# A change to a kernel

A Trainium2 kernel in Tile. Each change is traced through the code before it is run; then its result is given, and at the end why.

## The inputs

From the reference program:

~~~python
D_MODEL = 1024
BATCH = 1
SEQ = 1024
DEPTH = 1
DEC_BATCH = 1
DEC_SEQ = 64
PAST_LEN = 512
CHUNK = 64
D_HEAD = 64
H_FOX = (3 * D_MODEL // 8) // D_HEAD
H_SB = (3 * D_MODEL // 8) // D_HEAD
H_SGU = D_MODEL // D_HEAD - H_FOX - H_SB
W_FOX = H_FOX * D_HEAD
W_SB = H_SB * D_HEAD
W_SGU = H_SGU * D_HEAD
D_MIX = W_FOX + W_SGU + W_SB
D_IN = 3 * W_FOX + H_FOX + 2 * W_SGU + 3 * W_SB
SGU_CHUNK = 128
Q_BLOCK = 128
D_FF = 4 * D_MODEL
ALPHA = (2 * DEPTH) ** 0.25
BETA = (8 * DEPTH) ** -0.25
FORGET_BIAS = 2.0
LN_EPS = 1e-5
RMS_EPS = 1e-6
NEG_INF = -1e30
kernel_name = "hybrid_fox_sgu_stickbreak_stream_encoder"
_drawn_inputs = setup_inputs
def setup_inputs(seed: int = 0) -> dict:
    key = jax.random.key(seed)
    ks = jax.random.split(key, 24)
    nrm = lambda k, shape: jax.random.normal(k, shape, jnp.float32)
    return {
        "x_prompt": nrm(ks[0], (BATCH, SEQ, D_MODEL)),
        "x_sample": nrm(ks[1], (DEC_BATCH, DEC_SEQ, D_MODEL)),
        "cache_fox_k": nrm(ks[2], (DEPTH, DEC_BATCH, PAST_LEN, H_FOX, D_HEAD)),
        "cache_fox_v": nrm(ks[3], (DEPTH, DEC_BATCH, PAST_LEN, H_FOX, D_HEAD)),
        "cache_fox_logf": jax.nn.log_sigmoid(FORGET_BIAS + nrm(ks[4], (DEPTH, DEC_BATCH, PAST_LEN, H_FOX))),
        "cache_sb_k": nrm(ks[5], (DEPTH, DEC_BATCH, PAST_LEN, H_SB, D_HEAD)),
        "cache_sb_v": nrm(ks[6], (DEPTH, DEC_BATCH, PAST_LEN, H_SB, D_HEAD)),
        "w_in": nrm(ks[7], (DEPTH, D_MODEL, D_IN)) * D_MODEL ** -0.5,
        "b_f": FORGET_BIAS + 0.1 * nrm(ks[8], (DEPTH, H_FOX)),
        "g_v": 1.0 + 0.1 * nrm(ks[9], (DEPTH, W_SGU)),
        "b_v": 0.02 * nrm(ks[10], (DEPTH, W_SGU)),
        "w_s": nrm(ks[11], (DEPTH, H_SGU, SGU_CHUNK, SGU_CHUNK)) * SGU_CHUNK ** -0.5,
        "b_s": 1.0 + 0.1 * nrm(ks[12], (DEPTH, H_SGU, SGU_CHUNK)),
        "g_mix": 1.0 + 0.1 * nrm(ks[13], (DEPTH, D_MIX)),
        "w_out": nrm(ks[14], (DEPTH, D_MIX, D_MODEL)) * (D_MIX ** -0.5 * BETA),
        "ln1_g": 1.0 + 0.1 * nrm(ks[15], (DEPTH, D_MODEL)),
        "ln1_b": 0.02 * nrm(ks[16], (DEPTH, D_MODEL)),
        "w_up": nrm(ks[17], (DEPTH, D_MODEL, D_FF)) * D_MODEL ** -0.5,
        "w_down": nrm(ks[18], (DEPTH, D_FF, D_MODEL)) * (D_FF ** -0.5 * BETA),
        "ln2_g": 1.0 + 0.1 * nrm(ks[19], (DEPTH, D_MODEL)),
        "ln2_b": 0.02 * nrm(ks[20], (DEPTH, D_MODEL)),
    }
def setup_inputs(seed=0):
    import zlib
    import numpy as np
    out = dict(_drawn_inputs(seed))
    spreads = {}
    factors = {'cache_fox_logf': 5.011,
     'cache_sb_k': 3.608,
     'b_v': 2.739,
     'b_s': 5.44,
     'ln1_b': 2.751,
     'ln2_b': 2.955}
    for name, (base, spread) in spreads.items():
        noise = np.random.default_rng([zlib.crc32(name.encode()), seed]).standard_normal(out[name].shape)
        drawn = base * np.exp(spread * noise) if base else spread * noise
        out[name] = __import__('jax').numpy.asarray(drawn.astype(out[name].dtype))
    for name, factor in factors.items():
        out[name] = (out[name] * factor).astype(out[name].dtype)
    return out
~~~

## The kernel

This version passes the check below. Parts that the changes do not touch are left out, as marked.

~~~python
import math
from contextlib import ExitStack
import numpy as _np
import concourse.bass as bass
import concourse.tile as tile
from concourse import mybir
from concourse.bacc import Bacc
from concourse.bass_utils import run_bass_kernel_spmd
from concourse.masks import make_identity
F32 = mybir.dt.float32
F32R = mybir.dt.float32r
AF = mybir.ActivationFunctionType
ALU = mybir.AluOpType
AX = mybir.AxisListType
# ... lines 15 to 20 stand in the diff
TS = 64
TT = TP + TS
NB = TP // P
NT = NB + 1
PAST = 512
NPB = PAST // P
DH = 64
D_FF = 4096
ALPHA = 2.0 ** 0.25
LN_EPS = 1e-5
RMS_EPS = 1e-6
# ... lines 32 to 37 left out
def build(tc, a):
    nc = tc.nc
    es = ExitStack()
    with es:
        _build(nc, tc, a, es)
# ... lines 43 to 50 stand in the diff
    w_in = a["w_in"].rearrange("l d e -> (l d) e").rearrange("(k p) e -> p k e", p=P)
    w_out = a["w_out"].rearrange("l d e -> (l d) e").rearrange("(k p) e -> p k e", p=P)
    w_up = a["w_up"].rearrange("l d e -> (l d) e").rearrange("(k p) e -> p k e", p=P)
# ... lines 54 to 56 left out
    def xrows(t):
        return x_p[t * P:(t + 1) * P, :] if t < NB else x_s
    def bcast(row, n=P):
        return row.broadcast_to([n, row.shape[-1]])
    ident = cp.tile([P, P], F32, name="ident")
# ... lines 62 to 67 left out
    negh = cp.tile([P, 1], F32, name="negh")
# ... lines 69 to 71 left out
    lsum = cp.tile([P, NT, 6], F32, name="lsum")
    nc.gpsimd.memset(lsum, 1.0)
    o_dr = dr.tile([TT, D], F32, name="o_dr")
    u_dr = dr.tile([TT, 256], F32, name="u_dr")
    x1_dr = dr.tile([TT, D], F32, name="x1_dr")
    c_dr = dr.tile([6, TP + PAST + TS], F32, name="c_dr")
    def lo_sub(eng, out, src, hi):
# ... lines 79 to 87 stand in the diff
            nc.gpsimd.affine_select(m, m, pattern=[[-1, P]], compare_op=ALU.is_ge,
                                    fill=fill, base=base, channel_multiplier=1)
            r = cp.tile([P, P], F32R, name=name)
# ... lines 91 to 94 left out
        xT = [big.tile([P, 4, 2, TT], F32R, name=f"xT{i}", tag="xw") for i in range(2)]
        def x_load(t):
            xr = sp.tile([P, D], F32, name=f"xr{t}", tag="row", bufs=5)
            nc.sync.dma_start(xr[0:trows(t), :], xrows(t))
            return xr
        def x_trans(t, xr):
            n = trows(t)
            for g in range(2):
                pt = ps.tile([P, 4, P], F32, name=f"xtp{t}_{g}", tag="s", bufs=2)
# ... lines 104 to 106 left out
                hi = xT[g][:, :, 0, t * P:t * P + n]
                nc.scalar.activation(hi, pt[:, :, 0:n], AF.Copy)
                lo_sub(nc.vector, xT[g][:, :, 1, t * P:t * P + n], pt[:, :, 0:n], hi)
        def xh(k, h, c0, n):
            return xT[k // 4][:, k % 4, h, c0:c0 + n]
        def load_w(dst, c0, col, n):
            for g in range(2):
                hi = dst[:, 4 * g:4 * g + 4, 0, c0:c0 + n]
                lo = dst[:, 4 * g:4 * g + 4, 1, c0:c0 + n]
                rt = sp.tile([P, 4, 134], F32, name=f"raw{col}_{g}", tag="raw", bufs=2)
                raw = rt[:, :, 0:n]
# ... lines 118 to 128 stand in the diff
            for k in range(KT):
                for (hx, hw) in PASSES:
                    nc.tensor.matmul(out, xh(k, hx, t * P, n), wt[:, k, hw, n0:n1],
                                     start=(i == 0), stop=(i == 3 * KT - 1))
                    i += 1
# ... lines 134 to 140 stand in the diff
        def forget(fx):
            bf = sp.tile([P, 6], F32, name="bf")
            nc.sync.dma_start(bf, bcast(a["b_f"]))
            nc.vector.tensor_tensor(fx, fx, bf.unsqueeze(1).broadcast_to([P, NT, 6]), op=ALU.add)
            e = sp.tile([P, NT * 6], F32, name="f_e", tag="gl", bufs=3)
# ... lines 146 to 170 left out
            for gi, (srcs, off) in enumerate(((prompt, 0), (sample, TP))):
                m = len(srcs)
                L = sp.tile([6, NB, P], F32, name=f"cum{gi}", tag="row", bufs=5)
                tot = 0
                for g in range(0, m, 4):
                    pt = ps.tile([P, 4, P], F32, name=f"ftp{gi}_{g}", tag="s", bufs=2)
# ... lines 177 to 186 left out
                nc.vector.tensor_tensor_scan(Lf, rst.rearrange("p a b -> p (a b)")[:, 0:tot], Lf, 0.0,
                                             op0=ALU.mult, op1=ALU.add)
                car = sp.tile([6, NB], F32, name=f"car{gi}")
                nc.vector.tensor_tensor_scan(car[:, 0:m - 1], ones6.broadcast_to([6, m - 1]),
                                             L[:, 0:m - 1, P - 1:P].rearrange("p a b -> p (a b)"), 0.0,
                                             op0=ALU.mult, op1=ALU.add)
                for t in range(1, m):
                    w = min(P, tot - t * P)
# ... lines 195 to 201 stand in the diff
                for s in range(2):
                    dma_r(kpiece[s * DH:(s + 1) * DH, h, 0:n], khl[h * DH:(h + 1) * DH, s, 0:n])
        def kv_stage(st, tiles, kpiece, vpiece):
            j, wkv, nv = st["nm"], st["wkv"], st["nv"]
            kcol = st["hp"] * P
            kvs = []
            for i, t in enumerate(tiles):
                n = trows(t)
                if st["first"]:
# ... lines 211 to 217 stand in the diff
                    nc.vector.tensor_copy(fx[0:n, t, :], kv[0:n, 256:262])
                g = 0 if t < NB else 1
                r0 = t * P if t < NB else 0
                nc.sync.dma_start(flat(st["ok"][g])[r0:r0 + n, kcol:kcol + P], kv[0:n, 0:P])
                nc.sync.dma_start(flat(st["ov"][g])[r0:r0 + n, kcol:kcol + P], kv[0:n, P:2 * P])
                vs = kv[0:n, P:2 * P].rearrange("p (h c) -> p h c", h=2)
                vh = vpiece[0:n, i, :, 0:DH]
# ... lines 225 to 230 left out
                pk = ps.tile([P, 2 * P], F32, name=f"pk{j}_{tiles[0]}", tag="tr", bufs=1)
# ... lines 232 to 238 left out
        def q_stage(st, u):
            j, wq, scale = st["nm"], st["wq"], st["scale"]
            n = 256 if u < 3 else 320
            acc = ps.tile([P, 512], F32, name=f"q{j}_{u}", tag="acc", bufs=2)
            i = 0
            for k in range(KT):
                for (hx, hw) in PASSES:
                    nc.tensor.matmul(acc[:, 0:n], wq[:, k, hw, :], xh(k, hx, u * 256, n),
                                     start=(i == 0), stop=(i == 3 * KT - 1))
                    i += 1
# ... lines 249 to 259 stand in the diff
            if u == 3:
                for h in range(2):
                    for s in range(2):
                        dma_r(qsz[s * DH:(s + 1) * DH, h, :, h * DH:(h + 1) * DH],
                              qhl[h * DH:(h + 1) * DH, :, 256:320])
            st["qd"][u] = qd
            yield 0.109 * 8
        def softmax_rows(nm, chunks, cb, n, l_out):
            T = sp.tile([P, D], F32, name=f"T{nm}", tag="row", bufs=5)
# ... lines 269 to 277 left out
            s = sp.tile([P, D], F32, name=f"sg{nm}", tag="row", bufs=5)
            g = sp.tile([P, D], F32, name=f"sn{nm}", tag="row", bufs=5)
# ... lines 280 to 286 left out
        def qk_rows(nm, qd, h, half, nk, kp, msk):
            chunks = []
            for c0 in range(0, nk, 512):
                w = min(512, nk - c0)
                sps = ps.tile([P, 512], F32, name=f"S{nm}_{c0}", tag="s", bufs=2)
                for b0 in range(c0, c0 + w, 256):
                    n = min(256, nk - b0)
                    last = b0 + n == nk
# ... lines 295 to 301 left out
        def split_pt(pt, pth, n, rows=P):
            nc.scalar.activation(pth[0:rows, 0, 0:n], pt[0:rows, 0:n], AF.Copy)
            lo_sub(nc.vector, pth[0:rows, 1, 0:n], pt[0:rows, 0:n], pth[0:rows, 0, 0:n])
        class Unit:
# ... lines 306 to 321 left out
            def b_steps(self):
                st, u, h, rows = self.st, self.u, self.h, self.rows
                nm = f"{st['nm']}_{u}_{h}"
                o = ps.tile([P, 256], F32, name=f"o{nm}", tag="o", bufs=1)
                pths = {}
                def tr(m):
                    pt = ps.tile([P, 512], F32, name=f"pt{nm}_{m}", tag="pt", bufs=2)
                    blocks = [(2 * m, 0), (2 * m, 1)] + ([(2 * m + 1, 0)] if m < u else []) + [(2 * m + 1, 1)]
# ... lines 330 to 336 stand in the diff
                    pth, n = pths.pop(m)
                    v0, v1 = st["vp"][m][:, 0, h, :], st["vp"][m][:, 1, h, :]
                    o1 = o[:, 0:256] if m < u else o[:, P:256]
                    nc.tensor.matmul(o[:, 0:256], v0, pth[:, 0, 0:256], start=(m == 0), stop=False)
                    nc.tensor.matmul(o1, v1, pth[:, 0, 256:n], start=False, stop=False)
                    nc.tensor.matmul(o1, v1, pth[:, 1, 256:n], start=False, stop=False)
                    nc.tensor.matmul(o[:, 0:256], v0, pth[:, 1, 0:256], start=False, stop=(m == u))
                tr(0)
                yield 0.44
                for m in range(1, u + 1):
                    tr(m)
# ... lines 348 to 358 stand in the diff
                        nc.tensor.transpose(otp[:, half, :], osb[:, half * P:(half + 1) * P], ident)
                    nc.vector.tensor_reduce(ot[:, :, h * DH:(h + 1) * DH],
                                            otp.rearrange("p q (s c) -> p q c s", s=2), axis=AX.X, op=ALU.add)
                    if h == 1:
                        oc = st["ocol"]
                        nc.sync.dma_start(o_dr[u * 256:(u + 1) * 256, oc:oc + P].rearrange("(q p) c -> p q c", p=P), ot)
                c_list.append(c_step)
                yield 0.44
        c_list = []
        class Sample:
            def __init__(self, st):
                self.st = st
            def load(self):
                st = self.st
                nm, hp = st["nm"], st["hp"]
                self.kr = []
                self.vr = []
                for m in range(2):
# ... lines 377 to 390 stand in the diff
                        nc.tensor.transpose(pk[:, t * P:(t + 1) * P], self.kr[m][:, t, :], ident)
                    k_stack(pk, self.kc[m], 256, f"c{nm}_{m}")
                    for t in range(2):
                        vh, vl = self.vc[m][:, t, :, 0:DH], self.vc[m][:, t, :, DH:P]
                        vr = self.vr[m][:, t, :].rearrange("p (h c) -> p h c", h=2)
                        nc.gpsimd.tensor_copy(vh, vr)
                        lo_sub(nc.gpsimd, vl, vr, vh)
                    yield 0.22
            def a_steps(self):
                st = self.st
                nm, hp, kn = st["nm"], st["hp"], st["kn"]
                fox = st["fox"]
                msk = m_fox if fox else m_sb
                kc = self.kc
# ... lines 405 to 422 left out
                    cb = sp.tile([P, nk], F32, name=f"cbs{nm}", tag="row", bufs=5)
# ... lines 424 to 430 left out
                else:
                    self.row = stick_rows(nm + "s", ch, nk)
                yield 1.3
            def b_steps(self):
                st = self.st
                nm, vn, vc, row = st["nm"], st["vn"], self.vc, self.row
                nk = PAST + TS
                o = ps.tile([P, 256], F32, name=f"os{nm}", tag="o", bufs=1)
# ... lines 439 to 449 stand in the diff
                for kb in range(NPB):
                    for s in range(2):
                        nc.tensor.matmul(o, pth[:, s, kb * P:(kb + 1) * P], vc[kb // 2][:, kb % 2, :, :],
                                         start=(i == 0), stop=False)
# ... lines 454 to 460 stand in the diff
                                            axis=AX.X, op=ALU.add)
                oc = st["ocol"]
                nc.sync.dma_start(o_dr[TP:TT, oc:oc + P], ot[0:TS, 0, :])
                yield 1.1
        def gelu(out, src, n, w, nm):
            t1 = sp.tile([P, 256], F32, name=f"g1{nm}", tag="gl", bufs=3)
            nc.scalar.activation(t1[0:n, 0:w], src, AF.Square)
            nc.vector.scalar_tensor_tensor(t1[0:n, 0:w], t1[0:n, 0:w], 1.0 / GELU_C, src, op0=ALU.add, op1=ALU.mult)
            nc.scalar.activation(t1[0:n, 0:w], t1[0:n, 0:w], AF.Sigmoid, scale=GELU_S)
            nc.vector.tensor_tensor(out, t1[0:n, 0:w], src, op=ALU.mult)
        def sgu_load(col, nm):
            w = sp.tile([P, KT, 2, 262], F32R, name=nm, tag="wkv", bufs=1)
            load_w(w, 0, col, P)
# ... lines 474 to 480 stand in the diff
                nc.gpsimd.affine_select(wsr[:, g, :], wsr[:, g, :], pattern=[[-1, P]], compare_op=ALU.is_ge,
# ... lines 482 to 498 stand in the diff
                n, nn = trows(t), t % 4 + 1
                for g in range(4):
# ... lines 501 to 507 stand in the diff
                                         acc[0:n, 0:nn * DH].rearrange("p (q c) -> p q c", q=nn),
                                         AF.Identity, bias=bs[0:n, g:g + 1])
                    oc = 384 + g * DH
                    if t == NB:
                        nc.sync.dma_start(o_dr[TP:TT, oc:oc + DH], so[0:n, 0, :])
                    else:
                        nc.sync.dma_start(o_dr[(t - 3) * P:(t + 1) * P, oc:oc + DH].rearrange("(q p) c -> p q c", p=P), so)
            for t in range(NT):
                n = trows(t)
                q = t % 4
                if q == 0:
                    vh = sp.tile([P, 4, 256], F32R, name=f"vh{t}", tag="cbr", bufs=2)
                    vl = sp.tile([P, 4, 256], F32R, name=f"vl{t}", tag="cbr", bufs=2)
                acc = ps.tile([P, 512], F32, name=f"sgv{t}", tag="acc", bufs=2)
                yield from tok_mm(acc[0:n, 0:256], wv, t, 0, 256)
                v = sp.tile([P, 256], F32, name=f"sgvv{t}", tag="gl", bufs=3)
                gelu(v[0:n], acc[0:n, 0:256], n, 256, f"v{t}")
                st = sp.tile([P, 8], F32, name=f"sgst{t}", tag="st", bufs=3)
                nc.vector.bn_stats(st[0:n, 0:6], v[0:n])
                nc.vector.bn_aggr(st[0:n, 6:8], st[0:n, 0:6])
                nc.gpsimd.tensor_scalar(st[0:n, 0:1], st[0:n, 7:8], LN_EPS, None, op0=ALU.add)
                nc.gpsimd.tensor_tensor(st[0:n, 0:1], st[0:n, 0:1], negh[0:n], op=ALU.pow)
                nc.vector.tensor_scalar(v[0:n], v[0:n], st[0:n, 6:7], st[0:n, 0:1], op0=ALU.subtract, op1=ALU.mult)
                nc.gpsimd.tensor_tensor(v[0:n], v[0:n], gv[0:n], op=ALU.mult)
                nc.gpsimd.tensor_tensor(v[0:n], v[0:n], bv[0:n], op=ALU.add)
                if t == NB:
                    nc.sync.dma_start(a["s_sgu_v"].rearrange("l b t c -> (l b t) c"), v[0:n])
# ... lines 535 to 543 stand in the diff
                n = trows(t)
                acc = ps.tile([P, 512], F32, name=f"sgu{t}", tag="acc", bufs=2)
                yield from tok_mm(acc[0:n, 0:256], wu, t, 0, 256)
                u = sp.tile([P, 256], F32, name=f"sguu{t}", tag="gl", bufs=3)
                gelu(u[0:n], acc[0:n, 0:256], n, 256, f"u{t}")
                nc.sync.dma_start(u_dr[t * P:t * P + n, :], u[0:n])
                yield 0.109 * 8
        pairs = []
        for fox, hp in ((True, 2), (True, 1), (True, 0), (False, 0), (False, 1), (False, 2)):
            first = not pairs
            pre = "fox" if fox else "sb"
            pairs.append(dict(
                fox=fox, hp=hp, first=first, nm=pre + str(hp), nv=262 if first else 256,
                scale=-0.125 if fox else 0.125, qd={}, kp=[], vp=[],
# ... lines 558 to 561 left out
        def load_kv(st):
            st["wkv"] = sp.tile([P, KT, 2, 262], F32R, name=f"wkv{st['nm']}", tag="wkv", bufs=1)
            load_w(st["wkv"], 0, st["off"][1] + st["hp"] * P, P)
            load_w(st["wkv"], P, st["off"][2] + st["hp"] * P, P + (6 if st["first"] else 0))
        def load_q(st):
            st["wq"] = sp.tile([P, KT, 2, P], F32R, name=f"wq{st['nm']}", tag="wq", bufs=1)
            load_w(st["wq"], 0, st["off"][0] + st["hp"] * P, P)
# ... lines 569 to 581 stand in the diff
            yield from kv_stage(st, [NB], st["kn"], st["vn"])
        live = {"qd": 0, "kp": 0, "kn": 0}
        def slots(tag, n, cap):
            while live[tag] + n > cap:
# ... lines 586 to 592 left out
        def fill():
# ... lines 594 to 605 left out
            yield from q_some(5, (0, 1))
            yield from kv_all(5)
            done.add((5, "kv"))
# ... lines 609 to 614 stand in the diff
                for u in range(4):
                    for h in range(2):
                        seq.append((j, u, h, Unit(st, u, h)))
                seq.append((j, 4, 0, Sample(st)))
# ... lines 619 to 631 left out
                                cb = sp.tile([P, TP], F32, name=f"cb{st['nm']}_{hh}", tag="cbr", bufs=2)
# ... lines 633 to 691 left out
        while f_live or a_live:
# ... lines 693 to 719 left out
            elif f_live:
                try:
# ... lines 722 to 727 left out
                    n_f += 1
                    if x_next and n_f % 6 == 0:
                        xrs[x_next[0]] = x_load(x_next[0])
# ... lines 731 to 738 stand in the diff
        nc.vector.bn_stats(st[0:n, 6:12], y[0:n, 512:1024])
        nc.vector.bn_aggr(st[0:n, 12:14], st[0:n, 0:12].rearrange("p (a b) -> p a b", a=2))
        nc.gpsimd.tensor_scalar(st[0:n, 0:1], st[0:n, 13:14], LN_EPS, None, op0=ALU.add)
        nc.gpsimd.tensor_tensor(st[0:n, 0:1], st[0:n, 0:1], negh[0:n], op=ALU.pow)
# ... lines 743 to 908 stand in the diff
                    nc.sync.dma_start(dst, acc_of(t)[0:n, :])
_INS = ["x_prompt", "x_sample", "cache_fox_k", "cache_fox_v", "cache_fox_logf", "cache_sb_k", "cache_sb_v",
        "w_in", "b_f", "g_v", "b_v", "w_s", "b_s", "g_mix", "w_out", "ln1_g", "ln1_b", "w_up", "w_down",
        "ln2_g", "ln2_b"]
_OUTS = [("y_prompt", (1, TP, D)), ("y_sample", (1, TS, D)),
         ("p_fox_k", (1, 1, TP, 6, DH)), ("p_fox_v", (1, 1, TP, 6, DH)), ("p_fox_logf", (1, 1, TP, 6)),
         ("p_sb_k", (1, 1, TP, 6, DH)), ("p_sb_v", (1, 1, TP, 6, DH)),
         ("s_fox_k", (1, 1, TS, 6, DH)), ("s_fox_v", (1, 1, TS, 6, DH)), ("s_fox_logf", (1, 1, TS, 6)),
         ("s_sb_k", (1, 1, TS, 6, DH)), ("s_sb_v", (1, 1, TS, 6, DH)), ("s_sgu_v", (1, 1, TS, 256))]
def kernel(**inputs):
    arrays = {n: _np.ascontiguousarray(inputs[n]) for n in _INS}
    nc = Bacc("TRN2", target_bir_lowering=False, num_devices=1)
# ... lines 921 to 927 stand in the diff
    return tuple(r.results[0][n] for n, _ in _OUTS)
~~~

## The check

Each version is built for the chip and then run in the instruction-level simulator with its race detector on. The run must end, and the outputs must be finite and agree with the reference within bounds. A version can fail by a data race, a semaphore race, a deadlock, NaN or inf, wrong values, a read of memory that it has not written, or a refusal by the build. The simulator fills memory that was never written with NaN and refuses most reads of bytes that still belong to an earlier tile. Tile gives a tile its slot at its first write; tiles of one tag take their slots in the order in which the code first writes them, while other ready work may be reordered; a deadlock over slots is found when the kernel is built. The race detector takes semaphore waits and drains, with what follows from them, as order. Queue order serves between TensorE's matmuls and transposes, except in the row-tile case below; on another engine it does not order a compute instruction's write after an earlier compute instruction's read, whatever the distance. It also counts as data races, when nothing orders them, two engines on one PSUM bank and 32-partition quadrant, reads included; two matmuls from different row tiles of one tiling mode into one bank and quadrant; and two Pool instructions in which different Q7 cores both read or both write the same 16 partitions, the cores being counted from each operand's start partition. A wait on an engine's compute instruction covers its earlier compute instructions. Most reads of SBUF or PSUM bytes last written under another tensor's name are refused, padding included.

## Change 1, to the kernel above

~~~diff
--- before.py
+++ after.py
@@ -15,6 +15,7 @@
 PSUM = bass.MemoryType.PSUM
 DRAM = bass.MemoryType.DRAM
 P = 128
+PASSES = ((0, 0), (0, 1), (1, 0))
 D = 1024
 KT = D // P
 TP = 1024
@@ -43,8 +44,8 @@
 def _build(nc, tc, a, es):
     def trows(t):
         return P if t < NB else TS
-    cp = es.enter_context(tc.tile_pool(name="cp", bufs=1))
-    big = es.enter_context(tc.tile_pool(name="big", bufs=2))
+    cp = es.enter_context(tc.tile_pool(name="cp", bufs=1, side="left"))
+    big = es.enter_context(tc.tile_pool(name="big", bufs=2, side="left"))
     dr = es.enter_context(tc.tile_pool(name="dr", bufs=1, space=DRAM))
     x_p = a["x_prompt"].rearrange("b t d -> (b t) d")
     x_s = a["x_sample"].rearrange("b t d -> (b t) d")
@@ -79,9 +80,13 @@
         eng.tensor_tensor(out, src, hi.bitcast(F32), op=ALU.subtract)
     def dma_r(out, in_):
         nc.sync.dma_start(out.bitcast(F32), in_.bitcast(F32))
+    gmx = cp.tile([P, KT], F32, name="gmx")
+    nc.sync.dma_start(gmx, a["g_mix"].rearrange("l (k p) -> p (l k)", p=P))
+    ps = es.enter_context(tc.tile_pool(name="ps", bufs=2, space=PSUM))
+    p12 = ExitStack()
+    sp = p12.enter_context(tc.tile_pool(name="sp", bufs=1, side="left"))
     with ExitStack() as p1:
-        sp = p1.enter_context(tc.tile_pool(name="sp", bufs=1))
-        ps = p1.enter_context(tc.tile_pool(name="ps1", bufs=2, space=PSUM))
+        sa = p1.enter_context(tc.tile_pool(name="sa", bufs=1, side="right"))
         def mask(name, base, fill):
             m = sp.tile([P, P], F32, name=name + "_f", tag="gl", bufs=3)
             nc.gpsimd.memset(m, 0.0)
@@ -118,11 +123,15 @@
                 nc.sync.dma_start(raw, w_in[:, 4 * g:4 * g + 4, col:col + n])
                 nc.scalar.activation(hi, raw, AF.Copy)
                 lo_sub(nc.gpsimd, lo, raw, hi)
-        PASSES = ((0, 0), (0, 1), (1, 0))
         later = []
+        MIXLAG = 6
         def flush():
-            while later:
-                later.pop(0)()
+            now = list(later)
+            later.clear()
+            for fn in now:
+                fn()
+        def delay(n, fn):
+            later.append(fn if n == 0 else (lambda: delay(n - 1, fn)))
         def tok_mm(out, wt, t, n0, n1):
             n = trows(t)
             i = 0
@@ -134,7 +143,7 @@
                     if i % 8 == 0 and i < 24:
                         yield 0.109 * 8
                         flush()
-        qsz = sp.tile([P, 2, 2, P], F32R, name="qsz")
+        qsz = sa.tile([P, 2, 2, P], F32R, name="qsz")
         nc.vector.memset(qsz.bitcast(F32), 0.0)
         fx = sp.tile([P, NT, 6], F32, name="fx")
         nc.gpsimd.memset(fx, 0.0)
@@ -195,7 +204,7 @@
                     nc.vector.tensor_scalar(L[:, t, 0:w], L[:, t, 0:w], car[:, t - 1:t], None, op0=ALU.add)
                 nc.sync.dma_start(c_dr[:, off:off + tot], Lf)
         def k_stack(pk, kpiece, n, nm):
-            khl = sp.tile([P, 2, 320], F32R, name=f"khl{nm}", tag="hl", bufs=2)
+            khl = sa.tile([P, 2, 320], F32R, name=f"khl{nm}", tag="hl", bufs=2)
             nc.scalar.activation(khl[:, 0, 0:n], pk, AF.Copy)
             lo_sub(nc.vector, khl[:, 1, 0:n], pk, khl[:, 0, 0:n])
             for h in range(2):
@@ -211,7 +220,7 @@
                     x_trans(t, xrs[t])
                 acc = ps.tile([P, 512], F32, name=f"kv{j}_{t}", tag="acc", bufs=2)
                 yield from tok_mm(acc[0:n, 0:nv], wkv, t, 0, nv)
-                kv = sp.tile([P, 262], F32, name=f"kvs{j}_{t}", tag="kvs", bufs=2)
+                kv = sa.tile([P, 262], F32, name=f"kvs{j}_{t}", tag="kvs", bufs=2)
                 kvs.append(kv)
                 nc.scalar.activation(kv[0:n, 0:nv], acc[0:n, 0:nv], AF.Copy)
                 if nv > 256:
@@ -249,11 +258,11 @@
                     if i % 8 == 0 and i < 24:
                         yield 0.109 * 8
                         flush()
-            qhl = sp.tile([P, 2, 320], F32R, name=f"qhl{j}_{u}", tag="hl", bufs=2)
+            qhl = sa.tile([P, 2, 320], F32R, name=f"qhl{j}_{u}", tag="hl", bufs=2)
             nc.scalar.activation(qhl[:, 0, 0:n], acc[:, 0:n], AF.Copy, scale=scale)
             nc.vector.scalar_tensor_tensor(qhl[:, 1, 0:n], acc[:, 0:n], scale, qhl[:, 0, 0:n].bitcast(F32),
                                            op0=ALU.mult, op1=ALU.subtract)
-            qd = sp.tile([P, 2, 2, 256], F32R, name=f"qd{j}_{u}", tag="qd", bufs=2)
+            qd = sa.tile([P, 2, 2, 256], F32R, name=f"qd{j}_{u}", tag="qd", bufs=2)
             for h in range(2):
                 for s in range(2):
                     dma_r(qd[s * DH:(s + 1) * DH, h, :, :], qhl[h * DH:(h + 1) * DH, :, 0:256])
@@ -330,7 +339,7 @@
                     for bi, (kb, half) in enumerate(blocks):
                         nc.tensor.transpose(pt[:, bi * P:(bi + 1) * P], rows[half][:, kb * P:(kb + 1) * P], ident)
                     n = len(blocks) * P
-                    pth = sp.tile([P, 2, 512], F32R, name=f"pth{nm}_{m}", tag="pth", bufs=2)
+                    pth = sa.tile([P, 2, 512], F32R, name=f"pth{nm}_{m}", tag="pth", bufs=2)
                     split_pt(pt, pth, n)
                     pths[m] = (pth, n)
                 def av(m):
@@ -348,11 +357,11 @@
                     av(m - 1)
                     yield 0.88
                 av(u)
-                osb = sp.tile([P, 256], F32, name=f"osb{nm}", tag="osb", bufs=1)
+                osb = sa.tile([P, 256], F32, name=f"osb{nm}", tag="osb", bufs=1)
                 nc.scalar.activation(osb, o, AF.Copy)
                 def c_step():
                     if h == 0:
-                        st["ot"] = sp.tile([P, 2, P], F32, name=f"ot{nm}", tag="ot", bufs=1)
+                        st["ot"] = sa.tile([P, 2, P], F32, name=f"ot{nm}", tag="ot", bufs=1)
                     ot = st["ot"]
                     otp = ps.tile([P, 2, P], F32, name=f"otp{nm}", tag="tr", bufs=1)
                     for half in range(2):
@@ -377,14 +386,14 @@
                     r = slice(m * 256, (m + 1) * 256)
                     c = slice(hp * P, (hp + 1) * P)
                     for src, dst in ((st["ck"], self.kr), (st["cv"], self.vr)):
-                        raw = sp.tile([P, 2, P], F32, name=f"{src}{hp}_{m}", tag="ckv", bufs=4)
+                        raw = sa.tile([P, 2, P], F32, name=f"{src}{hp}_{m}", tag="ckv", bufs=4)
                         nc.sync.dma_start(raw, flat(src)[r, c].rearrange("(t p) c -> p t c", p=P))
                         dst.append(raw)
             def prep_steps(self):
                 st = self.st
                 nm = st["nm"]
-                self.kc = [sp.tile([P, 2, 256], F32R, name=f"kc_{nm}_{m}", tag="kp", bufs=9) for m in range(2)]
-                self.vc = [sp.tile([P, 2, 2, P], F32R, name=f"vc_{nm}_{m}", tag="vp", bufs=9) for m in range(2)]
+                self.kc = [sa.tile([P, 2, 256], F32R, name=f"kc_{nm}_{m}", tag="kp", bufs=9) for m in range(2)]
+                self.vc = [sa.tile([P, 2, 2, P], F32R, name=f"vc_{nm}_{m}", tag="vp", bufs=9) for m in range(2)]
                 for m in range(2):
                     pk = ps.tile([P, 256], F32, name=f"pkc{nm}_{m}", tag="tr", bufs=1)
                     for t in range(2):
@@ -439,11 +448,11 @@
                 pt = ps.tile([P, 512], F32, name=f"pts{nm}", tag="pt", bufs=2)
                 for kb in range(NPB):
                     nc.tensor.transpose(pt[:, kb * P:(kb + 1) * P], row[:, kb * P:(kb + 1) * P], ident)
-                pth = sp.tile([P, 2, 512], F32R, name=f"pths{nm}", tag="pth", bufs=2)
+                pth = sa.tile([P, 2, 512], F32R, name=f"pths{nm}", tag="pth", bufs=2)
                 split_pt(pt, pth, 512)
                 pn = ps.tile([P, 512], F32, name=f"ptn{nm}", tag="pt", bufs=2)
                 nc.tensor.transpose(pn[0:TS, 0:P], row[:, PAST:nk], ident)
-                ptn = sp.tile([P, 2, 512], F32R, name=f"ptnn{nm}", tag="pth", bufs=2)
+                ptn = sa.tile([P, 2, 512], F32R, name=f"ptnn{nm}", tag="pth", bufs=2)
                 split_pt(pn, ptn, P, TS)
                 yield 0.55
                 i = 0
@@ -454,7 +463,7 @@
                         i += 1
                 for s in range(2):
                     nc.tensor.matmul(o, ptn[0:TS, s, 0:P], vn[0:TS, 0, :, :], start=False, stop=(s == 1))
-                ot = sp.tile([P, 2, P], F32, name=f"ots{nm}", tag="ot", bufs=1)
+                ot = sa.tile([P, 2, P], F32, name=f"ots{nm}", tag="ot", bufs=1)
                 for h in range(2):
                     nc.vector.tensor_reduce(ot[0:TS, 0, h * DH:(h + 1) * DH],
                                             o[h * DH:(h + 1) * DH, h * P:(h + 1) * P].rearrange("p (s c) -> p c s", s=2),
@@ -474,7 +483,7 @@
             load_w(w, P, col + P, P)
             return w
         def sgu_v(wv):
-            wst = [sp.tile([P, 2, 2, P], F32R, name=f"wst{i}") for i in range(2)]
+            wst = sp.tile([P, 4, 2, P], F32R, name="wst", tag="wst")
             wsr = sp.tile([P, 4, P], F32, name="wsr", tag="cbr", bufs=2)
             nc.sync.dma_start(wsr, a["w_s"].rearrange("l g i j -> i (l g) j"))
             for g in range(4):
@@ -482,17 +491,16 @@
                                         fill=0.0, base=0, channel_multiplier=1)
             bs = sp.tile([P, 4], F32, name="bs")
             nc.sync.dma_start(bs, a["b_s"].rearrange("l g i -> i (l g)"))
-            gv = sp.tile([P, 256], F32, name="gv")
+            gvb = sp.tile([P, 2, 256], F32, name="gvb", tag="raw", bufs=2)
+            gv, bv = gvb[:, 0, :], gvb[:, 1, :]
             nc.sync.dma_start(gv, bcast(a["g_v"]))
-            bv = sp.tile([P, 256], F32, name="bv")
             nc.sync.dma_start(bv, bcast(a["b_v"]))
             def prep():
                 pt = ps.tile([P, 4, P], F32, name="wstp", tag="pt", bufs=2)
                 for g in range(4):
                     nc.tensor.transpose(pt[:, g, :], wsr[:, g, :], ident)
-                for i in range(2):
-                    nc.scalar.activation(wst[i][:, :, 0, :], pt[:, 2 * i:2 * i + 2, :], AF.Copy)
-                    lo_sub(nc.vector, wst[i][:, :, 1, :], pt[:, 2 * i:2 * i + 2, :], wst[i][:, :, 0, :])
+                nc.scalar.activation(wst[:, :, 0, :], pt, AF.Copy)
+                lo_sub(nc.vector, wst[:, :, 1, :], pt, wst[:, :, 0, :])
             later.append(prep)
             vh = vl = None
             def mix(t, vh, vl):
@@ -501,7 +509,7 @@
                     acc = ps.tile([P, 512], F32, name=f"sgm{t}_{g}", tag="acc", bufs=2)
                     for i, (hv, hw) in enumerate(PASSES):
                         nc.tensor.matmul(acc[0:n, 0:nn * DH].rearrange("p (q c) -> p q c", q=nn),
-                                         wst[g // 2][0:n, g % 2, hw, 0:n], (vh, vl)[hv][0:n, 0:nn, g * DH:(g + 1) * DH],
+                                         wst[0:n, g, hw, 0:n], (vh, vl)[hv][0:n, 0:nn, g * DH:(g + 1) * DH],
                                          start=(i == 0), stop=(i == 2))
                     so = sp.tile([P, 4, DH], F32, name=f"so{t}_{g}", tag="gl", bufs=3)
                     nc.scalar.activation(so[0:n, 0:nn, :],
@@ -535,9 +543,7 @@
                 nc.scalar.activation(vh[0:n, q, :], v[0:n], AF.Copy)
                 lo_sub(nc.gpsimd, vl[0:n, q, :], v[0:n], vh[0:n, q, :])
                 if t == NB or q == 3:
-                    def go(t=t, vh=vh, vl=vl):
-                        later.append(lambda: later.append(lambda: mix(t, vh, vl)))
-                    go()
+                    delay(MIXLAG, lambda t=t, vh=vh, vl=vl: mix(t, vh, vl))
                 yield 0.109 * 8
         def sgu_u(wu):
             for t in range(NT):
@@ -569,13 +575,13 @@
         def kv_all(j):
             st = pairs[j]
             nm = st["nm"]
-            st["kn"] = sp.tile([P, 2, TS], F32R, name=f"kn{nm}", tag="kn", bufs=2)
-            st["vn"] = sp.tile([P, 1, 2, P], F32R, name=f"vn{nm}", tag="vn", bufs=2)
+            st["kn"] = sa.tile([P, 2, TS], F32R, name=f"kn{nm}", tag="kn", bufs=2)
+            st["vn"] = sa.tile([P, 1, 2, P], F32R, name=f"vn{nm}", tag="vn", bufs=2)
             yield from slots("kn", 1, 2)
             for u in range(4):
                 yield from slots("kp", 1, 7)
-                kt = sp.tile([P, 2, 256], F32R, name=f"kp{nm}_{u}", tag="kp", bufs=9)
-                vt = sp.tile([P, 2, 2, P], F32R, name=f"vp{nm}_{u}", tag="vp", bufs=9)
+                kt = sa.tile([P, 2, 256], F32R, name=f"kp{nm}_{u}", tag="kp", bufs=9)
+                vt = sa.tile([P, 2, 2, P], F32R, name=f"vp{nm}_{u}", tag="vp", bufs=9)
                 st["kp"].append(kt)
                 st["vp"].append(vt)
                 yield from kv_stage(st, [2 * u, 2 * u + 1], kt, vt)
@@ -609,6 +615,17 @@
             wu = sgu_load(OFF_U, "wu")
             yield from q_some(5, (2, 3))
             yield from sgu_u(wu)
+            load_wo()
+        wo = []
+        def load_wo():
+            wo.extend(big.tile([P, 4, 2, D], F32R, name=f"wo{i}", tag="xw") for i in range(2))
+            for k in range(KT):
+                raw = sp.tile([P, D], F32, name=f"rwo{k}", tag="cbr", bufs=2)
+                nc.sync.dma_start(raw, w_out[:, k, :])
+                nc.vector.tensor_scalar(raw, raw, gmx[:, k:k + 1], None, op0=ALU.mult)
+                hi = wo[k // 4][:, k % 4, 0, :]
+                nc.scalar.activation(hi, raw, AF.Copy)
+                lo_sub(nc.vector if k % 2 else nc.gpsimd, wo[k // 4][:, k % 4, 1, :], raw, hi)
         def attn():
             seq = []
             for j, st in enumerate(pairs):
@@ -731,8 +748,8 @@
                         x_next.pop(0)
                 except StopIteration:
                     f_live = False
-                    flush()
-        flush()
+                    while later:
+                        flush()
     def layer_norm(pool, y, n, gb, bb, nm):
         st = pool.tile([P, 14], F32, name=f"lst{nm}", tag="lst", bufs=2)
         nc.vector.bn_stats(st[0:n, 0:6], y[0:n, 0:512])
@@ -743,166 +760,169 @@
         nc.vector.tensor_scalar(y[0:n], y[0:n], st[0:n, 12:13], st[0:n, 0:1], op0=ALU.subtract, op1=ALU.mult)
         nc.gpsimd.tensor_tensor(y[0:n], y[0:n], gb[0:n], op=ALU.mult)
         nc.vector.tensor_tensor(y[0:n], y[0:n], bb[0:n], op=ALU.add)
-    xpool = es.enter_context(tc.tile_pool(name="xpool", bufs=1))
+    xpool = es.enter_context(tc.tile_pool(name="xpool", bufs=1, side="right", reuse_waits="tile"))
     x1T = xpool.tile([P, KT, 2, TT], F32R, name="x1T")
-    with ExitStack() as p2:
-        sp = p2.enter_context(tc.tile_pool(name="sp2", bufs=1))
-        ps = p2.enter_context(tc.tile_pool(name="ps2", bufs=2, space=PSUM))
-        wo = [big.tile([P, 4, 2, D], F32R, name=f"wo{i}", tag="xw") for i in range(2)]
+    gb1 = sp.tile([P, 2, D], F32, name="gb1", tag="wq", bufs=1)
+    g1, b1 = gb1[:, 0, :], gb1[:, 1, :]
+    nc.sync.dma_start(g1, bcast(a["ln1_g"]))
+    nc.sync.dma_start(b1, bcast(a["ln1_b"]))
+    rge = sp.tile([P, NT, 16], F32, name="rge", tag="gl", bufs=3)
+    nc.gpsimd.memset(rge, RMS_EPS)
+    nc.vector.scalar_tensor_tensor(rge[:, :, 0:6], lsum, RMS_EPS, lsum, op0=ALU.mult, op1=ALU.mult)
+    oTb = sp.tile([P, 2, KT, 2, P], F32R, name="oTb", tag="wkv", bufs=1)
+    os_, ys = {}, {}
+    def prep(t):
+        n = trows(t)
+        o = sp.tile([P, D], F32, name=f"oo{t}", tag="row", bufs=5)
+        nc.sync.dma_start(o[0:n], o_dr[t * P:t * P + n, :])
+        uu = sp.tile([P, 256], F32, name=f"uu{t}", tag="gl", bufs=3)
+        nc.sync.dma_start(uu[0:n], u_dr[t * P:t * P + n, :])
+        y = sp.tile([P, D], F32, name=f"y{t}", tag="row", bufs=5)
+        nc.sync.dma_start(y[0:n], xrows(t))
+        ys[t] = y
+        nc.gpsimd.tensor_tensor(o[0:n, 384:640], o[0:n, 384:640], uu[0:n], op=ALU.mult)
+        sq = sp.tile([P, D], F32, name=f"sq{t}", tag="cbr", bufs=2)
+        nc.scalar.activation(sq[0:n], o[0:n], AF.Square)
+        ss = sp.tile([P, 16], F32, name=f"ss{t}", tag="ss", bufs=2)
+        nc.vector.tensor_reduce(ss[0:n], sq[0:n].rearrange("p (h c) -> p h c", c=DH), axis=AX.X, op=ALU.add)
+        nc.vector.scalar_tensor_tensor(ss[0:n], ss[0:n], 1.0 / DH, rge[0:n, t, :], op0=ALU.mult, op1=ALU.add)
+        nc.gpsimd.tensor_tensor(ss[0:n], ss[0:n], negh[0:n].broadcast_to([n, 16]), op=ALU.pow)
+        o3 = o[0:n].rearrange("p (h c) -> p h c", c=DH)
+        nc.vector.tensor_tensor(o3, o3, ss[0:n].unsqueeze(2).broadcast_to([n, 16, DH]), op=ALU.mult)
+        os_[t] = o
+    def trans(t, src, dst, c0, nm):
+        n = trows(t)
+        for g in range(2):
+            pt = ps.tile([P, 4, P], F32, name=f"{nm}{t}_{g}", tag="pt", bufs=2)
+            for k in range(4):
+                c = (4 * g + k) * P
+                nc.tensor.transpose(pt[:, k, 0:n], src[0:n, c:c + P], ident[0:n, 0:n])
+            hi = dst[:, 4 * g:4 * g + 4, 0, c0:c0 + n]
+            nc.scalar.activation(hi, pt[:, :, 0:n], AF.Copy)
+            lo_sub(nc.vector, dst[:, 4 * g:4 * g + 4, 1, c0:c0 + n], pt[:, :, 0:n], hi)
+    def o_trans(t):
+        trans(t, os_.pop(t), oTb[:, t % 2], 0, "op")
+    def mix_mm(t, acc, ks):
+        n = trows(t)
+        for k in ks:
+            for (hx, hw) in PASSES:
+                for half in range(2):
+                    cs = slice(half * 512, (half + 1) * 512)
+                    nc.tensor.matmul(acc[half][0:n], oTb[:, t % 2, k, hx, 0:n], wo[k // 4][:, k % 4, hw, cs],
+                                     start=(k == 0 and hx + hw == 0), stop=(k == KT - 1 and hx == 1))
+    prep(0)
+    o_trans(0)
+    prep(1)
+    for t in range(NT):
+        n, y = trows(t), ys[t]
+        acc = [ps.tile([P, 512], F32, name=f"mx{t}_{half}", tag=("acc", "s")[half], bufs=2) for half in range(2)]
+        mix_mm(t, acc, range(0, 3))
+        if t + 1 < NT:
+            o_trans(t + 1)
+        mix_mm(t, acc, range(3, 6))
+        if t > 0:
+            trans(t - 1, ys[t - 1], x1T, (t - 1) * P, "xp")
+        mix_mm(t, acc, range(6, 8))
+        if t + 2 < NT:
+            prep(t + 2)
+        for half in range(2):
+            cs = slice(half * 512, (half + 1) * 512)
+            nc.vector.scalar_tensor_tensor(y[0:n, cs], y[0:n, cs], ALPHA, acc[half][0:n], op0=ALU.mult, op1=ALU.add)
+        layer_norm(sp, y, n, g1, b1, f"a{t}")
+        nc.sync.dma_start(x1_dr[t * P:t * P + n, :], y[0:n])
+    def split_w(w_hi, w_lo, raw):
+        nc.scalar.activation(w_hi, raw, AF.Copy)
+        lo_sub(nc.gpsimd, w_lo, raw, w_hi)
+    raw = sp.tile([P, KT, P], F32, name="ru0", tag="row", bufs=5)
+    nc.sync.dma_start(raw, w_up[:, :, 0:P])
+    wu0 = oTb[:, 1]
+    split_w(wu0[:, :, 0, :], wu0[:, :, 1, :], raw)
+    last = NT - 1
+    hb = big.tile([P, 4, 2, TT], F32R, name="hb", tag="xw")
+    accp = big.tile([P, NB, D], F32, name="accp", tag="xw")
+    groups = ((0, 384), (384, 384), (768, 320))
+    ZT = ("acc", "acc", "o", "tr")
+    zn = [0]
+    def up_group(f, w, c0, cn):
+        tag = ZT[zn[0] % 4]
+        zn[0] += 1
+        z = ps.tile([P, 512], F32, name=f"z{f}_{c0}", tag=tag, bufs=2 if tag == "acc" else 1)
+        i = 0
         for k in range(KT):
-            raw = sp.tile([P, D], F32, name=f"rwo{k}", tag="t4", bufs=3)
-            nc.sync.dma_start(raw, w_out[:, k, :])
-            hi = wo[k // 4][:, k % 4, 0, :]
-            nc.scalar.activation(hi, raw, AF.Copy)
-            lo_sub(nc.gpsimd, wo[k // 4][:, k % 4, 1, :], raw, hi)
-        gm = sp.tile([P, D], F32, name="gm")
-        nc.sync.dma_start(gm, bcast(a["g_mix"]))
-        g1 = sp.tile([P, D], F32, name="g1")
-        nc.sync.dma_start(g1, bcast(a["ln1_g"]))
-        b1 = sp.tile([P, D], F32, name="b1")
-        nc.sync.dma_start(b1, bcast(a["ln1_b"]))
-        rge = sp.tile([P, NT, 16], F32, name="rge")
-        nc.gpsimd.memset(rge, RMS_EPS)
-        nc.vector.scalar_tensor_tensor(rge[:, :, 0:6], lsum, RMS_EPS, lsum, op0=ALU.mult, op1=ALU.mult)
-        oTs, ys = {}, {}
-        def prep(t):
-            n = trows(t)
-            o = sp.tile([P, D], F32, name=f"oo{t}", tag="oo", bufs=2)
-            nc.sync.dma_start(o[0:n], o_dr[t * P:t * P + n, :])
-            uu = sp.tile([P, 256], F32, name=f"uu{t}", tag="uu", bufs=2)
-            nc.sync.dma_start(uu[0:n], u_dr[t * P:t * P + n, :])
-            y = sp.tile([P, D], F32, name=f"y{t}", tag="yy", bufs=3)
-            nc.sync.dma_start(y[0:n], xrows(t))
-            ys[t] = y
-            nc.gpsimd.tensor_tensor(o[0:n, 384:640], o[0:n, 384:640], uu[0:n], op=ALU.mult)
-            sq = sp.tile([P, D], F32, name=f"sq{t}", tag="t4", bufs=3)
-            nc.scalar.activation(sq[0:n], o[0:n], AF.Square)
-            ss = sp.tile([P, 16], F32, name=f"ss{t}", tag="ss", bufs=2)
-            nc.vector.tensor_reduce(ss[0:n], sq[0:n].rearrange("p (h c) -> p h c", c=DH), axis=AX.X, op=ALU.add)
-            nc.vector.scalar_tensor_tensor(ss[0:n], ss[0:n], 1.0 / DH, rge[0:n, t, :], op0=ALU.mult, op1=ALU.add)
-            nc.gpsimd.tensor_tensor(ss[0:n], ss[0:n], negh[0:n].broadcast_to([n, 16]), op=ALU.pow)
-            o3 = o[0:n].rearrange("p (h c) -> p h c", c=DH)
-            nc.vector.tensor_tensor(o3, o3, ss[0:n].unsqueeze(2).broadcast_to([n, 16, DH]), op=ALU.mult)
-            nc.gpsimd.tensor_tensor(o[0:n], o[0:n], gm[0:n], op=ALU.mult)
-            return o
-        def trans(t, src, dst, c0, nm):
-            n = trows(t)
-            for g in range(2):
-                pt = ps.tile([P, 4, P], F32, name=f"{nm}{t}_{g}", tag="tp", bufs=3)
-                for k in range(4):
-                    c = (4 * g + k) * P
-                    nc.tensor.transpose(pt[:, k, 0:n], src[0:n, c:c + P], ident[0:n, 0:n])
-                hi = dst[:, 4 * g:4 * g + 4, 0, c0:c0 + n]
-                nc.scalar.activation(hi, pt[:, :, 0:n], AF.Copy)
-                lo_sub(nc.vector, dst[:, 4 * g:4 * g + 4, 1, c0:c0 + n], pt[:, :, 0:n], hi)
-        def o_trans(t, o):
-            oTs[t] = sp.tile([P, KT, 2, P], F32R, name=f"oT{t}", tag="oT", bufs=2)
-            trans(t, o, oTs[t], 0, "op")
-        def mix_mm(t):
-            n = trows(t)
-            oT, y = oTs.pop(t), ys[t]
-            acc = [ps.tile([P, 512], F32, name=f"mx{t}_{half}", tag="acc2", bufs=4) for half in range(2)]
-            i = 0
-            for k in range(KT):
-                for (hx, hw) in PASSES:
-                    for half in range(2):
-                        cs = slice(half * 512, (half + 1) * 512)
-                        nc.tensor.matmul(acc[half][0:n], oT[:, k, hx, 0:n], wo[k // 4][:, k % 4, hw, cs],
-                                         start=(i == 0), stop=(i == 3 * KT - 1))
-                    i += 1
-            for half in range(2):
-                cs = slice(half * 512, (half + 1) * 512)
-                nc.vector.scalar_tensor_tensor(y[0:n, cs], y[0:n, cs], ALPHA, acc[half][0:n], op0=ALU.mult, op1=ALU.add)
-        def norm1(t):
-            n, y = trows(t), ys[t]
-            layer_norm(sp, y, n, g1, b1, f"a{t}")
-            xa = sp.tile([P, D], F32, name=f"xa{t}", tag="t4", bufs=3)
-            nc.scalar.activation(xa[0:n], y[0:n], AF.Copy, scale=ALPHA)
-            nc.sync.dma_start(x1_dr[t * P:t * P + n, :], xa[0:n])
-        os_ = {0: prep(0)}
-        o_trans(0, os_.pop(0))
-        os_[1] = prep(1)
-        for t in range(NT):
-            mix_mm(t)
-            if t + 1 < NT:
-                o_trans(t + 1, os_.pop(t + 1))
-            if t > 0:
-                trans(t - 1, ys[t - 1], x1T, (t - 1) * P, "xp")
-            if t + 2 < NT:
-                os_[t + 2] = prep(t + 2)
-            norm1(t)
-        trans(NT - 1, ys[NT - 1], x1T, (NT - 1) * P, "xp")
+            for (hx, hw) in PASSES:
+                nc.tensor.matmul(z[:, 0:cn], w[:, k, hw, :], x1T[:, k, hx, c0:c0 + cn],
+                                 start=(i == 0), stop=(i == 3 * KT - 1))
+                i += 1
+        r = rpool.tile([P, 384], F32, name=f"r{f}_{c0}", tag="r", bufs=2)
+        nc.scalar.activation(r[:, 0:cn], z[:, 0:cn], AF.Relu)
+        hi = hb[:, f % 4, 0, c0:c0 + cn]
+        nc.scalar.activation(hi, r[:, 0:cn], AF.Square)
+        nc.gpsimd.tensor_tensor(r[:, 0:cn], r[:, 0:cn], r[:, 0:cn], op=ALU.mult)
+        lo_sub(nc.vector, hb[:, f % 4, 1, c0:c0 + cn], r[:, 0:cn], hi)
+    rpool = es.enter_context(tc.tile_pool(name="rpool", bufs=1, side="right", reuse_waits="tile"))
+    up_group(0, wu0, *groups[0])
+    up_group(0, wu0, *groups[1])
+    trans(last, ys[last], x1T, last * P, "xp")
+    up_group(0, wu0, *groups[2])
+    p12.close()
     with ExitStack() as p3:
-        sp = p3.enter_context(tc.tile_pool(name="sp3", bufs=1))
-        ps = p3.enter_context(tc.tile_pool(name="ps3", bufs=2, space=PSUM))
-        accp = big.tile([P, NB, D], F32, name="accp", tag="xw")
+        sp = p3.enter_context(tc.tile_pool(name="sp3", bufs=1, side="left", reuse_waits="tile"))
         accs = sp.tile([P, D], F32, name="accs")
         def acc_of(t):
             return accp[:, t, :] if t < NB else accs
         for t in range(NT):
             n = trows(t)
             nc.sync.dma_start(acc_of(t)[0:n, :], x1_dr[t * P:t * P + n, :])
-        hb = big.tile([P, 4, 2, TT], F32R, name="hb", tag="xw")
         NF = D_FF // P
-        FC = 2
-        groups = ((0, 384), (384, 384), (768, 320))
         def load_up(f):
-            raw = sp.tile([P, KT, P], F32, name=f"ru{f}", tag="raw", bufs=3)
+            raw = sp.tile([P, KT, P], F32, name=f"ru{f}", tag="raw", bufs=2)
             nc.sync.dma_start(raw, w_up[:, :, f * P:(f + 1) * P])
             w = sp.tile([P, KT, 2, P], F32R, name=f"wu{f}", tag="wu", bufs=2)
-            nc.scalar.activation(w[:, :, 0, :], raw, AF.Copy)
-            lo_sub(nc.gpsimd, w[:, :, 1, :], raw, w[:, :, 0, :])
+            split_w(w[:, :, 0, :], w[:, :, 1, :], raw)
             return w
         def load_dn(f):
-            raw = sp.tile([P, D], F32, name=f"rd{f}", tag="raw", bufs=3)
+            raw = sp.tile([P, D], F32, name=f"rd{f}", tag="raw", bufs=2)
             nc.sync.dma_start(raw, w_dn[f * P:(f + 1) * P, :])
-            w = sp.tile([P, 2, D], F32R, name=f"wd{f}", tag="wd", bufs=3)
-            nc.scalar.activation(w[:, 0, :], raw, AF.Copy)
-            lo_sub(nc.gpsimd, w[:, 1, :], raw, w[:, 0, :])
+            w = sp.tile([P, 2, D], F32R, name=f"wd{f}", tag="wd", bufs=4)
+            split_w(w[:, 0, :], w[:, 1, :], raw)
             return w
         def up(f):
             w = load_up(f)
-            for (c0, cn) in groups:
-                z = ps.tile([P, 512], F32, name=f"z{f}_{c0}", tag="z", bufs=3)
-                i = 0
-                for k in range(KT):
-                    for (hx, hw) in PASSES:
-                        nc.tensor.matmul(z[:, 0:cn], w[:, k, hw, :], x1T[:, k, hx, c0:c0 + cn],
-                                         start=(i == 0), stop=(i == 3 * KT - 1))
-                        i += 1
-                r = sp.tile([P, 384], F32, name=f"r{f}_{c0}", tag="r", bufs=2)
-                nc.scalar.activation(r[:, 0:cn], z[:, 0:cn], AF.Relu)
-                hi = hb[:, f % 4, 0, c0:c0 + cn]
-                nc.scalar.activation(hi, r[:, 0:cn], AF.Square)
-                nc.gpsimd.tensor_tensor(r[:, 0:cn], r[:, 0:cn], r[:, 0:cn], op=ALU.mult)
-                lo_sub(nc.vector, hb[:, f % 4, 1, c0:c0 + cn], r[:, 0:cn], hi)
+            for g in groups:
+                up_group(f, w, *g)
         def down(fs, wds, t):
             n = trows(t)
             for half in range(2):
                 cs = slice(half * 512, (half + 1) * 512)
-                d = ps.tile([P, 512], F32, name=f"d{fs[0]}_{t}_{half}", tag="d", bufs=4)
+                d = ps.tile([P, 512], F32, name=f"d{fs[0]}_{t}_{half}", tag=("s", "pt")[half], bufs=2)
                 i = 0
                 for f, w in zip(fs, wds):
                     for (hx, hw) in PASSES:
                         nc.tensor.matmul(d[0:n], hb[:, f % 4, hx, t * P:t * P + n], w[:, hw, cs],
                                          start=(i == 0), stop=(i == 3 * len(fs) - 1))
                         i += 1
-                nc.vector.tensor_tensor(acc_of(t)[0:n, cs], acc_of(t)[0:n, cs], d[0:n], op=ALU.add)
-        up(0)
-        for c in range(NF // FC):
-            fs = [c * FC, c * FC + 1]
-            up(fs[1])
-            wds = [load_dn(f) for f in fs]
-            if c + 1 < NF // FC:
+                ac = acc_of(t)[0:n, cs]
+                if fs[0] == 0:
+                    nc.vector.scalar_tensor_tensor(ac, ac, ALPHA, d[0:n], op0=ALU.mult, op1=ALU.add)
+                else:
+                    nc.vector.tensor_tensor(ac, ac, d[0:n], op=ALU.add)
+        chunks = [[2 * i, 2 * i + 1] for i in range(14)] + [[28, 29, 30, 31]]
+        for c, fs in enumerate(chunks):
+            if c + 1 < len(chunks):
+                up(fs[1])
+                wds = [load_dn(f) for f in fs]
                 up(fs[1] + 1)
             else:
-                g2 = sp.tile([P, D], F32, name="g2", tag="raw", bufs=3)
+                for f in fs[1:]:
+                    up(f)
+                wds = [load_dn(f) for f in fs]
+                g2 = sp.tile([P, D], F32, name="g2", tag="raw", bufs=2)
                 nc.sync.dma_start(g2, bcast(a["ln2_g"]))
-                b2 = sp.tile([P, D], F32, name="b2", tag="raw", bufs=3)
+                b2 = sp.tile([P, D], F32, name="b2", tag="raw", bufs=2)
                 nc.sync.dma_start(b2, bcast(a["ln2_b"]))
             for t in range(NT):
                 down(fs, wds, t)
-                if c + 1 == NF // FC:
+                if c + 1 == len(chunks):
                     n = trows(t)
                     layer_norm(sp, acc_of(t), n, g2, b2, f"b{t}")
                     dst = a["y_prompt"][0, t * P:(t + 1) * P, :] if t < NB else a["y_sample"][0]
@@ -921,7 +941,7 @@
     aps = {n: nc.dram_tensor(n, arrays[n].shape, F32, kind="ExternalInput").ap() for n in _INS}
     for n, s in _OUTS:
         aps[n] = nc.dram_tensor(n, s, F32, kind="ExternalOutput").ap()
-    with tile.TileContext(nc) as tc:
+    with tile.TileContext(nc, schedule_with_timeline_sim=True) as tc:
         build(tc, aps)
     nc.finalize()
     r = run_bass_kernel_spmd(nc, [arrays], core_ids=[0])
~~~

### Trace

**Step 1. The hunks in order.**
- `PASSES` moves to module level.
- `cp` and `big` get `side="left"`. `gmx` [128,8] is loaded. One PSUM pool `ps` now serves the whole kernel. `sp` lives on through the mix phase, and `sa` (right side) lives for phase 1 only.
- `flush` now runs a snapshot of `later`. `delay(n, fn)` and `MIXLAG = 6` are new.
- `qsz`, `khl`, `kv`, `qhl`, `qd`, `pth`, `osb`, `ot`, `ckv`, `kp`, `vp`, `kn` and `vn` move from `sp` to `sa`.
- `wst` becomes one tile [128,4,2,128]. `gv` and `bv` become halves of `gvb` under tag `raw`.
- The mix of a group of four `vh`/`vl` blocks goes through `delay(MIXLAG, ...)`.
- `load_wo` runs at the end of `fill`. It writes `wo` (tag `xw`) through `rwo` (tag `cbr`) and folds in `g_mix`.
- Phase 2 is rewritten on `sp` tags `row`, `gl`, `cbr`, `wq`, `wkv`, with `x1T` on the right side. The first FFN up block runs early. `ALPHA` moves to the first down. The last chunk has four blocks.
- `schedule_with_timeline_sim=True` is set.

**Step 2. PSUM tags.** The unified pool has `acc` 2, `s` 2, `pt` 2, `o` 1 and `tr` 1. That is 8 banks, the Trainium skill's count per partition. The largest tile printed is 512 fp32, one bank. It fits exactly.

**Step 3. `xw` order.** First writes come in the order xT0, xT1, wo0, wo1, hb, accp. `wo` follows `sgu_u`, the printed last user of xT before `load_wo()`. hb (4·2·1088·4 = 34816 B, equal to xT) is first written in `up_group(0, ...)`, after `mix_mm(8)` has read both wo tiles. accp comes later still. No tile waits on a later reader.

**Step 4. `g_mix` folding.** `w_out` is laid out as row k·128+p, and `gmx[:, k:k+1]` holds g_mix[k·128+p]. Scaling row d of the weight by g[d] equals scaling column d of `o`. The values agree.

**Step 5. Phase 2 slots.** `row` has 5 slots: o0, y0, o1, y1, o2, then y2 takes o0's, which `o_trans(0)` has already read. `gb1` is 2·1024·4 = 8192 B, equal to wq. `oTb` is 16384 B against wkv's 16768. `rge` holds one of three `gl` slots while `uu` uses the others. These close.

**Step 6. FFN values.** `x1_dr` now holds unscaled y. When `fs[0] == 0`, `ac*ALPHA + d` applies the factor once. Chunks 0..13 take f = 0..27 and the last takes 28..31. Before the last chunk, c = 13 runs `up(27)`, then `up(28)`; the last runs 29, 30, 31. hb indices 0..3 are distinct, and `wd` has 4 slots. `wu0 = oTb[:, 1]` is written after the last odd t (7) was read in `mix_mm(7)`. These agree.

**Step 7. How many flushes does a mix wait?** `delay(6)` appends a lambda. Each flush runs it once and it re-appends one level lower, because `flush` does `now = list(later)` and `later.clear()`. Flushes 1 to 5 lower it to `delay(1)`, flush 6 appends `fn` itself, and flush 7 runs `mix`.

In the old code `while later: later.pop(0)()` drained nested appends within one flush, so `mix` ran at the first flush after its group.

**Step 8. How many flushes occur per t?** In `tok_mm` the test is `i % 8 == 0 and i < 24`, with i ending at 24. It fires at i = 8 and 16, so two flushes per t. The group t = 0..3 is delayed at the end of t = 3. Flushes 1, 2 fall in t = 4; 3, 4 in t = 5; 5, 6 in t = 6; number 7 is the first of t = 7. So `mix(3)` is emitted inside t = 7. Whether lines 693 to 727 flush as well is not printed; the printed calls sit only in `tok_mm`, `q_stage` and at the end of `fill`.

**Step 9. Does vh/vl have slots for that?** `vh` and `vl` have tag `cbr`, `bufs=2`. At t = 0 they take both slots. At t = 4, `q == 0` makes a new pair, first written by `nc.scalar.activation(vh[0:n, q, :], v[0:n], AF.Copy)` and the `lo_sub` into `vl`. The first pair is still to be read by `mix(3)`, written three trips later. The new first write must therefore wait for matmuls that come later in the code.

Can the scheduler pull those matmuls forward? They depend on vh/vl of group 0 and `wst`, which are ready, but they also need `acc` and, for output, `gl` slots. Tags are first written in code order.

**Step 10. Run the tags forward.** `gl` has 3 slots, with order g1v4, sgvv4, g1v5, sgvv5, g1v6, sgvv6.
- t = 4: g1v4 and sgvv4 are written. sgvv4's last reads are the copies into vh/vl, which are blocked, so sgvv4 stays held. g1v4 is freed by gelu's last multiply.
- t = 5: g1v5 takes a slot and sgvv5 takes another. g1v5 is freed; sgvv5 stays held behind the same blocked vh/vl.
- t = 6: g1v6 takes the last slot. sgvv6 is written by `nc.vector.tensor_tensor(out, t1[0:n, 0:w], src, ...)`, which reads g1v6, so g1v6 cannot be released first. No slot remains.

`acc` has 2 slots. sgv6 is held because that multiply reads it. sgv7 takes sgv5's slot, and its gelu needs g1v7, behind sgvv6. `sgm3_0` comes after sgv7 in tag order and finds no `acc` slot. So `mix(3)` waits on sgv6, sgv6 on sgvv6's slot, that on sgvv4, that on vh4, and vh4 on `mix(3)`. The cycle is closed even with free reordering of other work.

**Step 11. Remaining places.** `gvb` keeps one of two `raw` slots until t = 8; the other still cycles for `load_w`. `load_wo` takes `cbr` slots after `sgu_u` and its 18 flushes, by which point the mixes have been emitted. Space growth is small within `sp` and cannot be totalled from the printed lines. `wst` is written whole by `prep` from a full `pt`, so no unwritten read appears.

**Step 12. Weighing.** The later phases hold up. The lag of seven flushes against a two-slot `cbr` pair makes a slot cycle, found at build time and so met before any value. The one doubt is an unprinted extra flush that could bring seven flushes before vh4. The forecast is a deadlock.

Verdict before the run: it deadlocks (chance of passing: 22 in 100).

### Result

The version deadlocked.

~~~text
DeadlockException: Deadlock detected!
Tile gb1_7797 (needed by I-7798, InstDMACopy from kernel.py::767) is waiting for a slot of tag 'wq' of pool 'sp' (bufs=1); all of that tag's slots are held by wqsb2_5388.
Tile raw2310_1_5834 (needed by I-5835, InstDMACopy from kernel.py::123) is waiting for a slot of tag 'raw' of pool 'sp' (bufs=2); all of that tag's slots are held by gvb_5406, raw2310_0_5830.
Tile wkvsb2_5829 (needed by I-5832, InstActivation from kernel.py::124) is waiting for a slot of tag 'wkv' of pool 'sp' (bufs=1); all of that tag's slots are held by wv_5033.
Tile sgm3_0_5725 (needed by I-5726, InstMatmult from kernel.py::511) is waiting for a slot of tag 'acc' of pool 'ps' (bufs=2); all of that tag's slots are held by sgv6_5675, sgv7_5716.
Tile vh4_5591 (needed by I-5632, InstActivation from kernel.py::543) is waiting for a slot of tag 'cbr' of pool 'sp' (bufs=2); all of that tag's slots are held by vh0_5409, vl0_5410.
Tile sgvv6_5700 (needed by I-5705, InstTensorTensor from kernel.py::479) is waiting for a slot of tag 'gl' of pool 'sp' (bufs=3); all of that tag's slots are held by g1v6_5701, sgvv4_5618, sgvv5_5659.
Tile pkcsb1_1_6056 (needed by I-6057, InstMatmult from kernel.py::400) is waiting for a slot of tag 'tr' of pool 'ps' (bufs=1); all of that tag's slots are held by pkcsb1_0_6030.
Tile cache_sb_v2_1_6879 (needed by I-6880, InstDMACopy from kernel.py::390) is waiting for a slot of tag 'ckv' of pool 'sa' (bufs=4); all of that tag's slots are held by cache_sb_k1_1_5262, cache_sb_k2_0_6873, cache_sb_k2_1_6877, cache_sb_v2_0_6875.
Tile osbsb1_3_0_6519 (needed by I-6520, InstActivation from kernel.py::361) is waiting for a slot of tag 'osb' of pool 'sa' (bufs=1); all of that tag's slots are held by osbsb1_2_1_6104.
Tile osb1_3_1_6544 (needed by I-6566, InstMatmult from kernel.py::349) is waiting for a slot of tag 'o' of pool 'ps' (bufs=1); all of that tag's slots are held by osb1_3_0_6125.
[cut]
~~~

## Trying a fix

Steps 7 to 10 found it. `MIXLAG = 6` emits `mix(3)` at t = 7: `vh4` lacks the `cbr` slots of `vh0` and `vl0`, `sgvv6` a `gl` slot, `sgm3_0` the `acc` slots of `sgv6`, `sgv7`. The mix must precede `vh4` in code: at most two flushes, so lag 1.

~~~diff
--- before.py
+++ after.py
@@ -125,5 +125,5 @@
                 lo_sub(nc.gpsimd, lo, raw, hi)
         later = []
-        MIXLAG = 6
+        MIXLAG = 1
         def flush():
             now = list(later)
~~~

`delay(1, ...)` emits the mix at the second flush. `tok_mm` has both by i = 16, so `mix(3)` precedes `vh4` and `mix(7)` precedes `vh8`; `mix(8)` falls in a later stage, before `load_wo` needs `cbr`. While `sgv4` accumulates, the four `sgm3` tiles can rotate through the other `acc` slot. No space is added. The risk is a second fault in the rewritten later phases, where pool reuse was hidden by this deadlock. Chance of passing: 80 in 100.

The patched version passed the check.

The pass confirms that the shorter lag cures the fault for the check; the patched version was not run on a chip. It gives up much of the lag: `mix` comes at the second flush, not the seventh. The cause's "must precede `vh4` in code: at most two flushes" is too strict: other ready work may be reordered, so a mix issued within t = 5 can still find slots. The later phases passed too.

## Why change 1 failed

The rule that decides comes from the check's terms: a tag's tiles get slots in code order, though other ready work may be reordered. Later code can therefore free a pair that an earlier write waits for, but only while its own accumulator and output still find slots. Before the change, `while later: later.pop(0)()` drained nested appends in one flush, so each mix came at the first flush after its group, before the next pair's first write.

On a chip. The build stops while the instructions are being ordered, so no program exists and nothing reaches a chip.

The trace in hindsight. Steps 7 to 10 decided it, and they hold: two flushes per t, seven flushes for the lag, then `acc` and `gl` run out. The message prints the same holders that step 10 derived.

Recounted and matching: 8 PSUM banks, 34816 B for hb, 8192 B for `gb1`, 16384 against 16768 B for `oTb`, 18 flushes in `sgu_u`.

Step 8 left open whether unprinted lines flush too. The ids settle it for this group: sgm3_0_5725 follows sgv7_5716 by nine, the tile and then eight matmuls, so `mix(3)` came at the first flush of t = 7. The `sp` space total that step 11 left open rested on left-out lines; the patched version, which adds no space, built. The trace named no second fault, and the run showed none.

To carry over. When a consumer is postponed by a count of flushes, convert the count into loop trips and check, tag by tag, that its inputs, its accumulator and its output still find slots, given the tiles that the trips in between hold while they wait for it.
